# A change to a kernel

A Trainium2 kernel in raw Bass. Each change is traced through the code before it is run; then its result is given, and at the end why.

## The inputs

From the reference program:

~~~python
D_MODEL = 1024
BATCH = 1
SEQ = 256
DEPTH = 2
DEC_BATCH = 8
DEC_SEQ = 1
PAST_LEN = 256
PAGE_SIZE = 128
D_MIX = D_MODEL
HEAD_DIM = 64
GROUP_W = D_MIX // 4
C_A = GROUP_W
CONV_A_W = 31
H_B = GROUP_W // HEAD_DIM
DV_B = HEAD_DIM
DK_B = HEAD_DIM // 2
GLA_RANK = 16
GLA_TAU = 16.0
GLA_CHUNK = 64
C_C = GROUP_W
CONV_C_W = 3
H_D = GROUP_W // HEAD_DIM
DH_D = HEAD_DIM
Q_BLOCK = 128
FORGET_BIAS_INIT = 3.0
D_FF = ((8 * D_MODEL // 3 + 127) // 128) * 128
EPS = 1e-6
NEG_INF = -1e30
OFF_A = 0
N_A = 2 * C_A
OFF_B = OFF_A + N_A
N_B = 2 * H_B * DK_B + 2 * H_B * DV_B + GLA_RANK
OFF_C = OFF_B + N_B
N_C = 3 * C_C
OFF_D = OFF_C + N_C
N_D = 3 * H_D * DH_D + H_D
N_IN = OFF_D + N_D
kernel_name = 'hymba_style_conformer_gla_shortconv_fox_decoder_step'
F32 = jnp.float32
~~~

The reference program's inputs, by name, type and shape:

~~~text
x_prompt: float32 [1, 256, 1024]
x_sample: float32 [8, 1, 1024]
state_conv_a: float32 [2, 8, 30, 256]
state_gla: float32 [2, 8, 4, 32, 64]
state_conv_c: float32 [2, 8, 2, 256]
cache_k: float32 [2, 20, 128, 4, 64]
cache_v: float32 [2, 20, 128, 4, 64]
cache_logf: float32 [2, 20, 128, 4]
page_table: int32 [8, 2]
ffn1_pre_g: float32 [2, 1024]
ffn1_post_g: float32 [2, 1024]
ffn1_w_gate: float32 [2, 1024, 2816]
ffn1_w_up: float32 [2, 1024, 2816]
ffn1_w_down: float32 [2, 2816, 1024]
mix_pre_g: float32 [2, 1024]
mix_post_g: float32 [2, 1024]
w_in: float32 [2, 1024, 2836]
w_out: float32 [2, 1024, 1024]
a_conv_w: float32 [2, 31, 256]
a_conv_b: float32 [2, 256]
a_ln_g: float32 [2, 256]
a_ln_b: float32 [2, 256]
b_gate_w2: float32 [2, 16, 128]
b_gate_b: float32 [2, 128]
b_out_norm_g: float32 [2, 256]
c_conv_w: float32 [2, 3, 256]
d_forget_b: float32 [2, 4]
ffn2_pre_g: float32 [2, 1024]
ffn2_post_g: float32 [2, 1024]
ffn2_w_gate: float32 [2, 1024, 2816]
ffn2_w_up: float32 [2, 1024, 2816]
ffn2_w_down: float32 [2, 2816, 1024]
~~~

## The kernel

This version passes the check below. Parts that the changes do not touch are left out, as marked.

~~~python
from contextlib import ExitStack
import concourse.bass as bass
from concourse import mybir
F32 = mybir.dt.float32
F32R = mybir.dt.float32r
I32 = mybir.dt.int32
ALU = mybir.AluOpType
ACT = mybir.ActivationFunctionType
AX = mybir.AxisListType
P = 128
L = 2
D = 1024
TP, TD = 256, 8
NT = TP + TD
KD = D // P
FF = 2816
KF = FF // P
NPOOL, PAGE, NPAGES = 20, 128, 2
EPS = 1e-6
LN_HALF = -0.6931471805599453
TAPS_A, TAPS_C = 31, 3
H = 4
DK, DV, CH = 32, 64, 64
GLA_TAU = 16.0
COLS = KD * P
ALR, FG, BQ, BK, AV, AG, BG, BV, DQ, DKK, DVV, CB, CC, CX = 0, 1, 2, 3, 4, 6, 8, 10, 12, 14, 16, 18, 19, 20
# ... lines 27 to 43 left out
for _n, _w in (("ident", 128), ("ones", TP), ("blk", 128), ("tri", 3 * P), ("lvm", 7 * CH), ("rst", TP),
               ("hv", H * DV), ("hvt", 2 * P), ("sel", H * P), ("heads", 2 * P), ("dec", TD)):
# ... lines 46 to 49 left out
YB, YC, YD, YA = 0, 2, 4, 6
# ... lines 51 to 56 left out
INIT = {"split_done": RING, "unit_done": RING, "gu_read": 4, "y_scaled": 2, "silu_ready": 2, "act_ready": 2, "act_lo": 2,
        "hg_hi": 8, "h_sq": 8, "h_acc": 9, "hg_ready": 8, "y_acc": 1, "y_sum": 1, "stored": 1}
def decoder_kernel(nc, ins, outs, per, tally):
    with ExitStack() as ctx:
        def sb(name, shape, dt=F32, scope=ctx):
            return scope.enter_context(nc.sbuf_tensor(name, shape, dt))
# ... lines 63 to 78 left out
        y_acc = sb("y_acc", [P, NT])
        h_acc = sb("h_acc", [P, NT])
# ... lines 81 to 83 left out
        with ExitStack() as scope:
            act_hi = sb("act_hi", [P, KF, NT], F32R, scope)
            act_lo = sb("act_lo", [P, KF, NT], F32R, scope)
            gate_s = sb("gate_s", [P, 2, NT], F32, scope)
            up_s = sb("up_s", [P, 2, NT], F32, scope)
            silu_s = sb("silu_s", [P, 2, NT], F32, scope)
            act_s = sb("act_s", [P, 2, NT], F32, scope)
        proj = sb("proj", [P, 24, NT])
        ym_hi = sb("ym_hi", [P, KD, NT], F32R)
        ym_lo = sb("ym_lo", [P, KD, NT], F32R)
        lv = sb("lv", [P, 6, TP])
        lvf = lv[:, :, :].rearrange("p a b -> p (a b)")
        o_sq = lvf[:, 0:2 * NT].rearrange("p (a b) -> p a b", a=2)
# ... lines 97 to 106 stand in the diff
        a_prod = smT_flat[:, 0:2 * TD * TAPS_A].rearrange("p (c b t) -> p c b t", c=2, b=TD)
        lft = ln_t[0:H, :]
        vtok = sb("vtok", [P, 2, TP])
        kdt = sb("kdt", [P, 2, P])
        state = sb("state", [P, H, H * DV])
        v_diag = state[:, :, :].rearrange("p a (b v) -> p (a b) v", v=DV)
        st_tmp = sb("st_tmp", [P, TD, DV])
# ... lines 114 to 127 left out
        st = sb("st", [P, TD, DV])
        lfp = sb("lfp", [H * TD, TP])
        lfn = sb("lfn", [H * TD, 1])
        pages = sb("pages", [P, 16, TP])
        table = sb("table", [1, TD * NPAGES], I32)
        z_pad = lvf[:, 2 * NT:2 * NT + 2 * (TP + 2)].rearrange("p (a b) -> p a b", a=2)
        a_part, a_term = (y_acc, h_acc), (rs_y, ln_t)
        la, bc = z_t[:, 0, :], z_t[:, 1, :]
        soft, eb = h_sq[:, 0, :], h_sq[:, 1, :]
# ... lines 137 to 144 stand in the diff
        landed = [ctx.enter_context(nc.semaphore(f"landed{i}")) for i in range(RING)]
        x_in = [ctx.enter_context(nc.semaphore(f"x_in{k}")) for k in range(KD)]
        setup = ctx.enter_context(nc.semaphore("setup"))
        started = ctx.enter_context(nc.semaphore("started"))
        def sig(name, times=1, n=1):
            tally[name] = tally.get(name, 0) + n * times
            return S[name], n
# ... lines 152 to 154 left out
        def const(name, cols, part=P):
            return con[0:part, CON[name]:CON[name] + cols]
        ident, ones, blk = const("ident", P), const("ones", P), const("blk", P)
# ... lines 158 to 189 left out
        def round_unit(eng, lead, reps):
# ... lines 191 to 193 left out
            eng.activation(w_hi[:, slot, 0:w], raw[:, slot, 0:w], ACT.Copy).then_inc(*sig("hi_ready", reps))
# ... lines 195 to 201 left out
        def multiply_unit(eng, out, slot, x_hi, x_lo, tiles, k0, first, last, reps, ready=None):
            for k in range(tiles):
# ... lines 204 to 208 left out
                mm = eng.matmul(out, a_lo, x_hi[:, k0 + k, :], start=False, stop=(last and k == tiles - 1))
            mm.then_inc(*sig("unit_done", reps))
        def unit_bank(n):
            return ub[n if n < 4 else n % 2]
        def multiply_first(eng, l, phase, x_hi, x_lo, banks, widths, ready, count):
            for k in range(KD):
                for s in range(GROUP):
# ... lines 216 to 224 left out
                    mm = eng.matmul(out, a_lo, x_hi[:, k, :], start=False, stop=k == KD - 1)
                    if k == KD - 1:
                        mm.then_inc(*sig("unit_done"))
        block = ctx.enter_context(nc.Block())
        @block.sync
        def _(sp):
# ... lines 231 to 241 left out
            def load_past(l, s):
                def load(dst, src):
                    sp.dma_start(dst, ins[src][bass.ds(l, 1)].rearrange("a p c -> p (a c)")).then_inc(*sig("past", n=16))
                if s < TD * NPAGES:
# ... lines 246 to 251 left out
                    sp.dma_start(pages[:, s, :], ins["cache_k"][bass.ds(page, 1)].rearrange("a p c -> p (a c)"))\
                      .then_inc(*sig("keys_in", n=16))
# ... lines 254 to 268 left out
            def store_states(l, part):
# ... lines 270 to 279 left out
                if part == 2:
                    sp.wait_ge(*at(l, "b_S", 3))
# ... lines 282 to 320 left out
        def _(pe):
            def feed_forward(l, q):
                f = q // 2
                gu, dn = f"gu{f}", f"dn{f}"
                def gate_up(i, s, reps):
# ... lines 326 to 328 left out
                    multiply_unit(pe, ub[s][:, 0:NT], s, hg_hi, hg_lo, KD, 0, True, True, reps)
                pe.wait_ge(*at(l, "gu_read", f * 44))
                multiply_first(pe, l, gu, hg_hi, hg_lo, ub, [P] * GROUP, "hg_ready", 8 * (q - 1))
                pe.wait_ge(setup, 16 * 3)
                pe.wait_ge(*at(l, "h_acc", 9 * q))
                pe.matmul(NORM, ones, h_acc[:, :], start=True, stop=True).then_inc(*sig("h_sum"))
# ... lines 335 to 339 left out
                def down(i, s, reps):
# ... lines 341 to 344 left out
                    multiply_unit(pe, ub[s // 3 % 2][:, 0:NT], s % RING, act_hi, act_lo, DN_TILES[part], 8 * part,
                                  part == 0, part == 2, reps,
                                  ready=(lambda k: pe.wait_ge(*at(l, "act_lo", f * 22 + k + 1))) if s < 3 and reps == 1 else None)
# ... lines 348 to 352 left out
            def output_norm(l, q):
                pe.wait_ge(*at(l, "y_acc", 8 * q + 8))
                pe.matmul(NORM, ones, y_acc[:, :], start=True, stop=False)
# ... lines 356 to 358 left out
            def keep_warm(times):
                for _ in range(times):
                    pe.matmul(mb[0][:, 0:TP], ones, const("ones", TP), start=True, stop=True)
            def after(l, **counts):
                pe.wait_ge(setup, 16 * 3)
                for name, k in counts.items():
                    pe.wait_ge(*at(l, name, k))
            def rows(i):
# ... lines 367 to 382 stand in the diff
                    for j in range(2):
                        mm = pe.transpose(bank[:, (2 * g + j) * P:(2 * g + j + 1) * P], src[:, j, g * P:(g + 1) * P], ident)
# ... lines 385 to 399 stand in the diff
                    mm = pe.matmul(ub[2 + c % 2][:, (c // 2) * TP:(c // 2 + 1) * TP], kdt[rows(c % 2), c // 2, :], vtok[rows(c % 2), c // 2, :],
# ... lines 401 to 408 stand in the diff
                        if c:
                            pe.matmul(out, state[:, c - 1, j * P:(j + 1) * P], qe[:, c * CH:(c + 1) * CH], start=True, stop=False)
                        for i in range(2):
                            h = 2 * j + i
                            mm = pe.matmul(out[rows(i), :], vtok[rows(c % 2), c // 2, h * DV:(h + 1) * DV],
                                           scores[rows(c % 2), (c // 2 * H + h) * CH:(c // 2 * H + h + 1) * CH], start=c == 0, stop=True)
                mm.then_inc(*sig("b_o"))
                after(l, b_prod=1)
                for b in range(TD):
                    for i in range(2):
                        mm = pe.matmul(mb[2][rows(i), 2 * b:2 * b + 2], st_tmp[:, b, :], const("hv", H * DV)[:, i * DV::2 * DV], start=True, stop=True)
                mm.then_inc(*sig("b_od"))
            def gla_norm(l):
                after(l, b_osq=1, d_sm=2)
                for j in range(2):
                    mm = pe.matmul(mb[j][:, 0:NT], blk, o_sq[:, j, :], start=True, stop=True)
                mm.then_inc(*sig("b_gn"))
            def conv_sum(l):
                after(l, a_all=2, a_db=1, d_sm=4)
                for c in range(2):
                    mm = pe.matmul(ub[2][:, 0:NT], ones, ymix[:, YA + c, :], start=c == 0, stop=c == 1)
                mm.then_inc(*sig("a_sum"))
            def conv_var(l):
                after(l, a_sq=1)
                for c in range(2):
                    mm = pe.matmul(ub[3][:, 0:NT], ones, a_sqr[:, c, :], start=c == 0, stop=c == 1)
                mm.then_inc(*sig("a_var"))
            def fox_scores(l, h):
                after(l, d_qm=2, d_cf=2, proj=16, b_og=3)
                for out, q0, n in ((fox_bank[h][:, 0:P], 0, P), (fox_bank[h][:, P:3 * P], P, TP)):
                    pe.matmul(out, qm[:, h, q0:q0 + P], proj[:, DKK + h // 2, 0:n], start=True, stop=False)
                    mm = pe.matmul(out, const("sel", H * P, H)[:, h * P:(h + 1) * P], cf[:, 0:n], start=False, stop=True)
                mm.then_inc(*sig("d_sc"))
            def fox_transposes(l, h):
# ... lines 443 to 445 left out
                for i in range(3):
                    mm = pe.transpose(mb[h % 2][:, i * P:(i + 1) * P], sm[:, h, i * P:(i + 1) * P], ident)
                mm.then_inc(*sig("d_pT"))
            def fox_outputs(l):
                after(l, d_pt=4, d_vt=1)
                for h in range(H):
                    out = mb[2][rows(h % 2), h // 2 * TP:(h // 2 + 1) * TP]
                    pe.matmul(out, vtok[:, 0, h * DV:(h + 1) * DV], smT[:, h, 0:TP], start=True, stop=False)
# ... lines 454 to 460 stand in the diff
                        for g in range(NPAGES):
                            mm = pe.matmul(out[:, g, 2 * j:2 * j + 2, 4 * group + b], pages[:, (4 * group + b) * NPAGES + g, j * P:(j + 1) * P],
                                           qm[:, 2 * j:2 * j + 2, TP + 4 * group + b], start=True, stop=True)
                mm.then_inc(*sig("d_dsc"))
            def decode_new(l):
                after(l, d_pm=2, d_scs=1)
                pe.matmul(mb[3][0:32, 320:321], pm[:, :, :].rearrange("p h b -> p (h b)"), ones[:, 0:1], start=True, stop=True)\
                  .then_inc(*sig("d_new"))
            def decode_transposes(l):
                after(l, d_scs=1)
                for g in range(NPAGES):
                    mm = pe.transpose(mb[3][0:32, 64 + g * P:64 + (g + 1) * P], sct[:, 32 * g:32 * (g + 1)], ident)
                mm.then_inc(*sig("d_dT"))
            def decode_back(l):
                after(l, d_dp=2)
                for g in range(NPAGES):
                    pe.transpose(mb[3][:, 384 + 32 * g:384 + 32 * (g + 1)], sd[:, g * PAGE:(g + 1) * PAGE], ident[0:32, 0:32])
                for j in range(2):
                    mm = pe.matmul(mb[3][:, 480 + TD * j:480 + TD * (j + 1)], const("heads", 2 * P, 32)[:, j * P:(j + 1) * P], p_new[:, :],
                                   start=True, stop=True)
                mm.then_inc(*sig("d_dpT"))
            def decode_outputs(l, sequences):
                after(l, d_ptd=1, **{"values_in0" if sequences[-1] < 4 else "values_in1": 128})
                for b in sequences:
                    for j in range(2):
                        col = 448 + (j * TD + b) * 2
                        for g in range(NPAGES):
                            mm = pe.matmul(mb[3][:, col:col + 2], pages[:, b * NPAGES + g, j * P:(j + 1) * P],
                                           ptd[:, g, 2 * j:2 * j + 2, b], start=g == 0, stop=g == 1)
                mm.then_inc(*sig("d_dpv"))
            def mix(l, n):
                if n == 4:
                    after(l, proj=1)
                    pe.matmul(mb[2][:, 0:NT], par[0:16, PAR["wa2"]:PAR["wa2"] + P], proj[0:16, ALR, :], start=True, stop=True).then_inc(*sig("b_z"))
# ... lines 495 to 529 left out
            def mixer(l):
                multiply_first(pe, l, "in", hg_hi, hg_lo, ub, IN_WIDTH, "hg_ready", 0)
                pe.wait_ge(*at(l, "h_acc", 9))
                pe.matmul(NORM, ones, h_acc[:, :], start=True, stop=True).then_inc(*sig("h_sum"))
# ... lines 534 to 553 left out
        def _(act):
            def input_tile(l, q, k, gain):
                act.activation(hg_hi[:, k, :], resid[:, k, :], ACT.Copy, scale=gain[:, k:k + 1]).then_inc(*sig("hg_hi"))
                if k >= 2:
                    act.wait_ge(*at(l, "h_acc", 9 * q + k))
                act.activation(h_sq[:, k % 2, :], resid[:, k, :], ACT.Square).then_inc(*sig("h_sq"))
            def output_tile(l, q, n, bank, b, reps):
                act.wait_ge(*at(l, "y_acc", 8 * q + n))
# ... lines 562 to 580 left out
            def feed_forward(l, q):
# ... lines 582 to 596 left out
                def round_act(j, b, reps):
                    act.wait_ge(*at(l, "act_ready", f * 22 + j + 1))
                    act.activation(tile_of(act_hi, j), act_s[:, b, :], ACT.Copy).then_inc(*sig("act_hi", reps))
# ... lines 600 to 602 left out
                def down(i, s, reps, lead):
                    round_unit(act, lead, reps)
                    if s % 3 == 2:
                        n, b = i * 4 + s // 3, s // 3 % 2
                        act.wait_ge(S["unit_done"], l * UNITS + PHASES[dn][0] + i * 12 + s + 1 + RING)
                        output_tile(l, q, n, ub[b], b, reps)
                steps(act, dn, l, down, 12)
                boundary(l, q)
            def after(l, **counts):
                for name, k in counts.items():
                    act.wait_ge(*at(l, name, k))
            def rows(i):
                return slice(CH * i, CH * (i + 1))
# ... lines 616 to 621 left out
            def level_decays(l, i):
                after(l, b_D=2 * i if i < 7 else 13)
                if i >= 3:
                    after(l, b_kt=i - 2, b_qbl=i - 2)
                act.activation(lv[:, 2 + i % 2, :], lv[:, i % 2, :], ACT.Exp, scale=1 / GLA_TAU).then_inc(*sig("b_E"))
            def mix(l, n):
                if n == 5:
                    after(l, b_z=1)
                    softplus(l, soft[:, :], mb[2][:, 0:NT], par[:, PAR["ba"]:PAR["ba"] + 1], "b_sp")
# ... lines 631 to 633 left out
                if n == 4:
                    after(l, proj=3)
                    act.activation(proj[:, BQ, :], proj[:, BQ, :], ACT.Copy, scale=DK ** -0.5).then_inc(*sig("b_qs"))
                if n == 6:
                    after(l, b_bc=2)
                    act.activation(eb[:, :], bc[:, :], ACT.Exp, scale=1 / GLA_TAU).then_inc(*sig("b_eb"))
# ... lines 640 to 642 left out
                if n == 10:
                    act.preload_act_table(ACT.Sigmoid)
                    after(l, proj=10)
                    act.activation(proj[:, AG:AG + 2, :], proj[:, AG:AG + 2, :], ACT.Sigmoid).then_inc(*sig("a_sg"))
                    act.activation(sg[:, :, :], proj[:, BG:BG + 2, :], ACT.Sigmoid).then_inc(*sig("b_sg"))
# ... lines 648 to 656 stand in the diff
                        act.activation(qm[rows(i), i::2, :], proj[rows(i), DQ:DQ + 2, :], ACT.Copy).then_inc(*sig("d_qm"))
                if n == 16:
                    after(l, d_dsc=2)
                    act.activation(sct[:, :], mb[3][:, 0:64], ACT.Copy).then_inc(*sig("d_scs"))
                if n == 17:
                    after(l, b_o=1)
                    o = ymix[:, YB:YB + 2, 0:TP].rearrange("p j (g c t) -> p j g c t", g=2, c=2)
                    for c in range(2):
                        act.activation(o[:, :, :, c, :].rearrange("p j g t -> p g j t"), mb[c][:, 0:TP].rearrange("p (g j t) -> p g j t", g=2, j=2),
                                       ACT.Copy).then_inc(*sig("b_og"))
                    after(l, b_od=1)
                    act.activation(ymix[:, YB:YB + 2, TP:NT], mb[2][:, 0:16].rearrange("p (b j) -> p j b", j=2), ACT.Copy).then_inc(*sig("b_og"))
# ... lines 669 to 671 left out
                if n == 20:
                    after(l, d_vT=1)
                    act.activation(vtok[:, :, :].rearrange("p a b -> p (a b)"), mb[2][:, :], ACT.Copy).then_inc(*sig("d_vt"))
# ... lines 675 to 677 left out
                if n == 21:
                    after(l, d_dpT=1)
                    act.activation(ptd[:, :, :, :].rearrange("p g h b -> p (g h b)"), mb[3][:, 384:448], ACT.Copy).then_inc(*sig("d_ptd"))
                    after(l, b_gn=1)
                    for j in range(2):
                        act.activation(o_rs[:, j, :], mb[j][:, 0:NT], ACT.Ln, bias=biases[:, 0:1], scale=1.0 / DV).then_inc(*sig("b_rs"))
# ... lines 684 to 687 left out
                    for h in range(H):
                        for b, part in ((0, slice(0, P)), (1, slice(P, 3 * P))):
# ... lines 690 to 697 left out
                if n == 23:
                    after(l, a_var=1)
                    act.activation(a_rs[:, :], ub[3][:, 0:NT], ACT.Ln, bias=biases[:, 0:1], scale=1.0 / 256).then_inc(*sig("a_rsd"))
# ... lines 701 to 704 left out
                    act.activation(ymix[:, YD:YD + 2, 0:TP], mb[2][:, :].rearrange("p (a b) -> p a b", a=2), ACT.Copy).then_inc(*sig("d_y"))
# ... lines 706 to 709 left out
            def round_mixed(l, first):
                after(l, **{YB: dict(b_y=1), YA: dict(a_y=2), YD: dict(d_y=1, d_dy=2), YC: dict(c_y=1, c_y1=1)}[first])
                for k in (first, first + 1):
                    act.activation(ym_hi[:, k, :], ymix[:, k, :], ACT.Copy).then_inc(*sig("ym_hi"))
            def probabilities(l, h):
                after(l, d_pT=h + 1)
                act.activation(smT[:, h, :], mb[h % 2][:, 0:3 * P], ACT.Copy).then_inc(*sig("d_pt"))
# ... lines 717 to 735 left out
            for k in range(KD):
# ... lines 737 to 739 left out
                act.activation(hg_hi[:, k, :], resid[:, k, :], ACT.Copy, scale=gain0[:, k:k + 1]).then_inc(S["hg_hi"], 1)
                if k >= 2:
                    act.wait_ge(S["h_acc"], k)
# ... lines 743 to 749 left out
        def _(dve):
# ... lines 751 to 754 left out
            def boundary(l, q):
                dve.wait_ge(*at(l, "ry_ready", 2 * q + 2))
                for k in range(KD + 2):
# ... lines 758 to 762 left out
                    if 1 <= k <= KD:
                        dve.wait_ge(*at(l, "z_ready", 8 * q + k))
                        dve.tensor_tensor(resid[:, k - 1, :], resid[:, k - 1, :], z_t[:, (k - 1) % 2, :], ALU.add)\
# ... lines 766 to 768 left out
            def feed_forward(l, q):
                f = q // 2
                gu, dn = f"gu{f}", f"dn{f}"
                def gate_up(i, s, reps, lead):
# ... lines 773 to 776 left out
                    if s % 2:
                        dve.wait_ge(S["unit_done"], l * UNITS + PHASES[gu][0] + i * 4 + s + RING)
                        dve.wait_ge(*at(l, "silu_ready", f * 22 + j - 1))
                        dve.tensor_tensor(gate_s[:, b, :], ub[s - 1][:, 0:NT], rs_h[:, :], ALU.mult)\
                           .then_inc(*sig("gu_read", reps))
                        dve.wait_ge(S["unit_done"], l * UNITS + PHASES[gu][0] + i * 4 + s + 1 + RING)
                        dve.wait_ge(*at(l, "act_ready", f * 22 + j - 1))
                        dve.tensor_tensor(up_s[:, b, :], ub[s][:, 0:NT], rs_h[:, :], ALU.mult)\
# ... lines 785 to 788 left out
            def after(l, **counts):
                for name, k in counts.items():
                    dve.wait_ge(*at(l, name, k))
            def log_sigmoid(l, out, x, bias, minus, name):
                dve.tensor_scalar(out, x, bias, 0.0, ALU.add, ALU.min).then_inc(*sig(name))
                after(l, **{name: 1})
                dve.tensor_tensor(out, out, minus, ALU.subtract).then_inc(*sig(name))
            def level_exponents(l, i):
                if i >= 3:
                    after(l, b_E=i - 2)
                out = lv[:, i % 2, :]
                if i == 7:
                    b, out = (t.rearrange("p (n m) -> p n m", m=CH) for t in (bc[:, 0:TP], out))
                    dve.tensor_tensor(out, b[:, :, CH - 1:CH].to_broadcast([P, TP // CH, CH]), b, ALU.subtract).then_inc(*sig("b_D"))
                    return
                m = LEVELS[i]
                b, out = (t.rearrange("p (n two m) -> p n two m", two=2, m=m) for t in (bc[:, 0:TP], out))
                mid = b[:, :, 0, m - 1:m].to_broadcast([P, TP // (2 * m), m])
                dve.tensor_tensor(out[:, :, 0, :], mid, b[:, :, 0, :], ALU.subtract).then_inc(*sig("b_D"))
                dve.tensor_tensor(out[:, :, 1, :], b[:, :, 1, :], mid, ALU.subtract).then_inc(*sig("b_D"))
# ... lines 809 to 826 stand in the diff
                        k = 2 * t + c
                        y, x, w = ymix[:, YA + c, 0:TP], a_pad[:, c, t:t + TP], par[:, PAR["acw"] + c * TAPS_A + t:PAR["acw"] + c * TAPS_A + t + 1]
                        if t == 0:
                            dve.tensor_scalar(y, x, w, par[:, PAR["acb"] + c:PAR["acb"] + c + 1], ALU.mult, ALU.add).then_inc(*sig("a_tap"))
                        else:
                            after(l, a_tap=k - 1)
                            dve.scalar_tensor_tensor(y, x, w, y, ALU.mult, ALU.add).then_inc(*sig("a_tap"))
            def mix(l, n):
                if n == 5:
                    after(l, b_z=1, b_sp=3)
                    log_sigmoid(l, la[:, :], mb[2][:, 0:NT], par[:, PAR["ba"]:PAR["ba"] + 1], soft[:, :], "b_la")
                    after(l, b_la=2)
                    dve.tensor_tensor_scan(bc[:, 0:TP], const("rst", TP), la[:, 0:TP], 0.0, ALU.mult, ALU.add).then_inc(*sig("b_bc"))
# ... lines 840 to 843 left out
                if n == 8:
# ... lines 845 to 847 left out
                    dve.tensor_tensor_scan(cf[:, 0:TP], const("ones", TP, H), lf[:, 0:TP], 0.0, ALU.mult, ALU.add).then_inc(*sig("d_cf"))
# ... lines 849 to 858 left out
                if n == 15:
                    after(l, b_kv=1, b_vb=1)
                    for c in range(2):
                        dve.tensor_tensor(state[:, c::2, :], ub[2 + c][:, :].rearrange("p (g v) -> p g v", g=2),
                                          const("hv", H * DV).unsqueeze(1).to_broadcast([P, 2, H * DV]), ALU.mult).then_inc(*sig("b_kvm"))
                    after(l, b_kvm=2)
                    for c in range(1, 4):
                        if c > 1:
# ... lines 867 to 873 stand in the diff
                    dve.tensor_tensor(st_tmp[:, :, :], st[:, :, :], proj[:, BQ, TP:NT].unsqueeze(2).to_broadcast([P, TD, DV]), ALU.mult)\
                       .then_inc(*sig("b_prod"))
                if n == 16:
                    after(l, past=PAST, lfn_in=16)
                    dve.tensor_tensor_scan(tail[:, :], const("ones", TP, H * TD), lfp[:, :], 0.0, ALU.mult, ALU.add).then_inc(*sig("d_ct"))
                    after(l, d_ct=1)
                    dve.tensor_tensor(dstat[:, 0:1], tail[:, TP - 1:TP], lfn[:, :], ALU.add).then_inc(*sig("d_ct"))
                    after(l, d_ct=2)
                    dve.tensor_scalar(tail[:, :], tail[:, :], -1.0, dstat[:, 0:1], ALU.mult, ALU.add).then_inc(*sig("d_ct"))
                if n == 18:
                    after(l, a_dp=2)
                    dve.tensor_reduce(ymix[:, YA:YA + 2, TP:NT], a_prod[:, :, :, :], AX.X, ALU.add).then_inc(*sig("a_dr"))
                    after(l, a_dr=1)
                    dve.tensor_tensor(ymix[:, YA:YA + 2, TP:NT], ymix[:, YA:YA + 2, TP:NT],
                                      par[:, PAR["acb"]:PAR["acb"] + 2].unsqueeze(2).to_broadcast([P, 2, TD]), ALU.add).then_inc(*sig("a_db"))
# ... lines 889 to 895 left out
                if n == 18:
                    after(l, d_dT=1, d_new=1, d_ct=3)
                    dve.scalar_tensor_tensor(sd[:, 0:TP], mb[3][0:H * TD, 64:64 + TP], DV ** -0.5, tail[:, :], ALU.mult, ALU.add).then_inc(*sig("d_ds"))
                    dve.tensor_scalar(sd[:, TP:TP + 1], mb[3][0:H * TD, 320:321], DV ** -0.5, None, ALU.mult).then_inc(*sig("d_ds"))
                    after(l, d_ds=2)
                    dve.tensor_reduce(dstat[:, 1:2], sd[:, :], AX.X, ALU.max, negate=True).then_inc(*sig("d_dmx"))
                if n == 19:
# ... lines 903 to 907 left out
                    dve.tensor_scalar(p_new[:, :], const("dec", TD, H * TD), sd[:, TP:TP + 1], None, ALU.mult).then_inc(*sig("d_dp"))
                if n in TAPS:
                    conv_taps(l, *TAPS[n])
                if n == 20:
                    after(l, a_tap=2 * A_DVE, a_ptap=2 * (TAPS_A - A_DVE))
                    for c in range(2):
                        dve.tensor_tensor(ymix[:, YA + c, 0:TP], ymix[:, YA + c, 0:TP], a_part[c][:, 0:TP], ALU.add).then_inc(*sig("a_all"))
                if n == 21:
# ... lines 916 to 924 left out
                    for b, part in ((0, slice(0, P)), (1, slice(P, 3 * P))):
                        dve.tensor_tensor(sm[:, :, part], sm[:, :, part],
                                          stats[:, 2, b * H:(b + 1) * H].unsqueeze(2).to_broadcast([P, H, P * (b + 1)]), ALU.mult).then_inc(*sig("d_pn"))
                if n == 22:
                    rest_mixed(l, YB)
                    after(l, a_sum=1)
                    for c in range(2):
                        dve.scalar_tensor_tensor(ymix[:, YA + c, :], ub[2][:, 0:NT], -1.0 / 256, ymix[:, YA + c, :], ALU.mult, ALU.add)\
                           .then_inc(*sig("a_cen"))
                if n == 24:
                    after(l, a_rsd=2)
                    dve.tensor_tensor(ymix[:, YA:YA + 2, :], ymix[:, YA:YA + 2, :], a_rs[:, :].unsqueeze(1).to_broadcast([P, 2, NT]), ALU.mult)\
# ... lines 937 to 944 left out
                    for t in range(TAPS_C):
                        for y_t, z_t1 in ((y[:, 0:TP], z[:, t:t + TP]), (y[:, TP:NT], z_dec[:, 1, :, t])):
                            if t == 0:
                                dve.tensor_scalar(y_t, z_t1, w[t], None, ALU.mult).then_inc(*sig("c_t1"))
                            else:
                                dve.scalar_tensor_tensor(y_t, z_t1, w[t], y_t, ALU.mult, ALU.add).then_inc(*sig("c_t1"))
# ... lines 951 to 953 left out
                    dve.tensor_tensor(d_tmp[:, :].rearrange("p (j b) -> p j b", j=2), mb[3][:, 480:496].rearrange("p (j b) -> p j b", j=2),
                                      proj[:, DVV:DVV + 2, TP:NT], ALU.mult).then_inc(*sig("d_dt"))
                    after(l, d_dt=1)
                    for i in range(2):
                        r = slice(CH * i, CH * (i + 1))
                        dve.tensor_tensor(ymix[r, YD:YD + 2, TP:NT], mb[3][r, 448 + i:480:2].rearrange("p (j b) -> p j b", j=2),
                                          d_tmp[r, :].rearrange("p (j b) -> p j b", j=2), ALU.add).then_inc(*sig("d_dy"))
# ... lines 961 to 965 left out
            def biased(l, h):
                after(l, d_sc=h + 1)
                dve.scalar_tensor_tensor(sm[:, h, :], fox_bank[h][:, 0:3 * P], DV ** -0.5, const("tri", 3 * P), ALU.mult, ALU.add).then_inc(*sig("d_sm"))
            def mixer(l):
                def evacuate(n):
                    m = IN_WIDTH[n]
                    dve.wait_ge(S["unit_done"], l * UNITS + PHASES["in"][0] + n + 1 + RING)
                    dve.tensor_tensor(proj[0:m, n, :], unit_bank(n)[0:m, 0:NT], rs_h[0:m, :], ALU.mult).then_inc(*sig("proj"))
                def inp(i, s, reps, lead):
# ... lines 975 to 980 stand in the diff
                steps(dve, "in", l, inp, 24)
                evacuate(23)
                mix(l, 24)
                for first in range(2, KD, 2):
                    rest_mixed(l, first)
# ... lines 986 to 1005 left out
        def _(pool):
            def output_squares(l, q):
                pool.wait_ge(*at(l, "y_sum", q))
                pool.tensor_tensor(y_acc[:, :], con[:, 0:NT], con[:, 0:NT], ALU.subtract).then_inc(*sig("y_acc"))
                for n in range(KD - 1):
                    pool.wait_ge(*at(l, "y_sq", 8 * q + n + 1))
                    pool.wait_ge(*at(l, "y_acc", 8 * q + n + 1))
                    pool.tensor_tensor(y_acc[:, :], y_acc[:, :], y_sq[:, n % 2, :], ALU.add).then_inc(*sig("y_acc"))
            def input_squares(l, q):
                pool.wait_ge(*at(l, "h_sum", q + 1))
                pool.tensor_tensor(h_acc[:, :], con[:, 0:NT], con[:, 0:NT], ALU.subtract).then_inc(*sig("h_acc"))
                for k in range(KD):
                    pool.wait_ge(*at(l, "h_sq", 8 * q + k + 1))
                    pool.wait_ge(*at(l, "h_acc", 9 * q + k + 1))
                    pool.tensor_tensor(h_acc[:, :], h_acc[:, :], h_sq[:, k % 2, :], ALU.add).then_inc(*sig("h_acc"))
            def feed_forward(l, q):
                f = q // 2
                def product(j, b, reps):
                    pool.wait_ge(*at(l, "gu_read", f * 44 + 2 * j + 2))
                    pool.wait_ge(*at(l, "silu_ready", f * 22 + j + 1))
                    pool.wait_ge(*at(l, "act_lo", f * 22 + j - 1))
                    pool.tensor_tensor(act_s[:, b, :], silu_s[:, b, :], up_s[:, b, :], ALU.mult).then_inc(*sig("act_ready", reps))
                def rest(j, b, reps):
                    pool.wait_ge(*at(l, "act_hi", f * 22 + j + 1))
                    pool.tensor_tensor(tile_of(act_lo, j), act_s[:, b, :], tile_of(act_hi, j).bitcast(F32), ALU.subtract)\
                        .then_inc(*sig("act_lo", reps))
# ... lines 1032 to 1041 left out
            def after(l, **counts):
                for name, k in counts.items():
                    pool.wait_ge(*at(l, name, k))
            def mix(l, n):
                if n == 0:
                    pool.wait_ge(setup, 16 * 3)
                    pool.wait_ge(S["unit_done"], l * UNITS + PHASES["in"][0] + RING)
                    after(l, stored=0)
                    zero = con[:, 0:2 * (TAPS_A - 1)].rearrange("p (a b) -> p a b", a=2)
                    pool.tensor_tensor(a_pad[:, :, 0:TAPS_A - 1], zero, zero, ALU.subtract).then_inc(*sig("a_z"))
# ... lines 1052 to 1069 stand in the diff
                    pool.tensor_tensor(a_dec[:, :, :, TAPS_A - 1], proj[:, AV:AV + 2, TP:NT], proj[:, AG:AG + 2, TP:NT], ALU.mult)\
                        .then_inc(*sig("a_in"))
                if n == 12:
                    after(l, proj=12, b_eb=1)
                    for j in range(2):
                        pool.tensor_tensor(v_diag[:, j * TD:(j + 1) * TD, :], proj[:, BV + j, TP:NT].unsqueeze(2).to_broadcast([P, TD, DV]),
                                           const("lvm", CH).unsqueeze(1).to_broadcast([P, TD, CH]), ALU.mult).then_inc(*sig("b_vx"))
                    pool.tensor_tensor(st[:, :, :], st[:, :, :], eb[:, TP:NT].unsqueeze(2).to_broadcast([P, TD, DV]), ALU.mult).then_inc(*sig("b_sde"))
                    after(l, b_sg=1)
                    pool.tensor_tensor(sg[:, :, :], sg[:, :, :], proj[:, BG:BG + 2, :], ALU.mult).then_inc(*sig("b_gs"))
                if n == 14:
                    after(l, b_kvd=1, b_sde=1)
                    pool.tensor_tensor(st[:, :, :], st[:, :, :], st_tmp[:, :, :], ALU.add).then_inc(*sig("b_sd"))
                    after(l, a_in=2)
                    for c in range(2):
                        pool.tensor_tensor(a_prod[:, c, :, :], a_dec[:, c, :, :],
                                           par[:, PAR["acw"] + c * TAPS_A:PAR["acw"] + (c + 1) * TAPS_A].unsqueeze(1).to_broadcast([P, TD, TAPS_A]),
                                           ALU.mult).then_inc(*sig("a_dp"))
                if n in (13, 15, 17):
                    first = A_DVE + (n - 13) // 2 * (TAPS_A - A_DVE) // 3
                    for t in range(first, A_DVE + ((n - 13) // 2 + 1) * (TAPS_A - A_DVE) // 3):
                        done = 2 * (t - A_DVE)
                        for c in range(2):
                            x = a_pad[:, c, t:t + TP]
                            w = par[:, PAR["acw"] + c * TAPS_A + t:PAR["acw"] + c * TAPS_A + t + 1].to_broadcast([P, TP])
# ... lines 1095 to 1101 left out
                        if t > A_DVE:
                            for c in range(2):
                                after(l, a_pmul=done - 1 + c)
                                pool.tensor_tensor(a_part[c][:, 0:TP], a_part[c][:, 0:TP], a_term[c][:, 0:TP], ALU.add).then_inc(*sig("a_ptap"))
                if n == 16:
                    after(l, d_qm=2, proj=16)
                    for j in range(2):
                        pool.tensor_tensor(pm[:, 2 * j:2 * j + 2, :], qm[:, 2 * j:2 * j + 2, TP:NT],
                                           proj[:, DKK + j, TP:NT].unsqueeze(1).to_broadcast([P, 2, TD]), ALU.mult).then_inc(*sig("d_pm"))
                if n == 24:
                    short_conv(l)
            def short_conv(l):
# ... lines 1114 to 1120 left out
                for t in range(TAPS_C):
                    out = c_tmp if t else y
                    w = par[:, PAR["ccw"] + t:PAR["ccw"] + t + 1]
                    pool.tensor_tensor(out[:, 0:TP], z[:, t:t + TP], w.to_broadcast([P, TP]), ALU.mult).then_inc(*sig("c_t"))
                    pool.tensor_tensor(out[:, TP:NT], z_dec[:, 0, :, t], w.to_broadcast([P, TD]), ALU.mult).then_inc(*sig("c_t"))
                    done += 2
                    if t:
                        after(l, c_t=done)
                        pool.tensor_tensor(y, y, c_tmp, ALU.add).then_inc(*sig("c_t"))
# ... lines 1130 to 1134 left out
            pool.memset(h_acc[:, :], 0.0).then_inc(S["h_acc"], 1)
            for k in range(KD):
                pool.wait_ge(S["h_sq"], k + 1)
                pool.wait_ge(S["h_acc"], k + 1)
                pool.tensor_tensor(h_acc[:, :], h_acc[:, :], h_sq[:, k % 2, :], ALU.add).then_inc(S["h_acc"], 1)
# ... lines 1140 to 1146 left out
OUTS = {"h": (P, KD, NT), "kv": (L, P, 4 * NT), "pf": (L, H, TP), "sf": (L, H * TD, 1), "sb": (L, P, TD * DV), "pc": (L, P, 2, 2),
        "pa": (L, P, 2, TAPS_A - 1), "sa": (L, P, 2 * TD * TAPS_A), "sc": (L, P, 2 * TD * TAPS_C)}
for _h in range(H):
    OUTS[f"pb{_h}"] = (L, DK, DV)
def states_in(a, g):
    import numpy as np
    f = np.ascontiguousarray
    for n, taps in (("a", TAPS_A), ("c", TAPS_C)):
        rows = np.zeros((L, P, 2, TD, taps), np.float32)
        rows[..., 0:taps - 1] = g[f"state_conv_{n}"].reshape(L, TD, taps - 1, 2, P).transpose(0, 4, 3, 1, 2)
        a[f"state_{n}"] = rows.reshape(L, P, 2 * TD * taps)
    a["state_b"] = f(g["state_gla"].transpose(0, 2, 3, 1, 4)).reshape(L, P, TD * DV)
    a["cache_k"] = f(g["cache_k"].reshape(L * NPOOL, PAGE, 2, P).transpose(0, 3, 2, 1)).reshape(L * NPOOL, P, 2 * PAGE)
    a["cache_v"] = f(g["cache_v"]).reshape(L * NPOOL, PAGE, H * DV)
    a["cache_f"] = f(g["cache_logf"].transpose(0, 1, 3, 2)).reshape(L * NPOOL, H, PAGE)
    a["table"] = f(g["page_table"]).reshape(1, TD * NPAGES)
def results(r):
    import numpy as np
    h = r["h"].transpose(2, 1, 0).reshape(NT, D)
    kv = r["kv"].reshape(L, P, 2, 2, NT).transpose(2, 0, 4, 3, 1).reshape(2, L, NT, H, DV)
    rows = {n: r["s" + n].reshape(L, P, 2, TD, taps)[..., 1:] for n, taps in (("a", TAPS_A), ("c", TAPS_C))}
    pa, pc = (r[n].transpose(0, 3, 2, 1).reshape(L, 1, -1, 2 * P) for n in ("pa", "pc"))
    sa, sc = (rows[n].transpose(0, 3, 4, 2, 1).reshape(L, TD, -1, 2 * P) for n in ("a", "c"))
    pb = np.stack([r[f"pb{i}"] for i in range(H)], 1).reshape(L, 1, H, DK, DV)
    sb = r["sb"].reshape(L, H, DK, TD, DV).transpose(0, 3, 1, 2, 4)
# ... lines 1172 to 1179 left out
PERS = {
    "past": 304, "keys_in": 256, "stored": 192, "lfn_in": 16, "values_in0": 128, "values_in1": 128, "unit_done":
    168, "h_sum": 3, "y_sum": 3, "b_z": 1, "b_sc": 7, "b_vT": 1, "b_kdT": 1, "b_vb": 1, "b_kv": 1, "d_dsc": 2,
    "b_o": 1, "b_od": 1, "d_new": 1, "d_dT": 1, "d_sc": 4, "d_vT": 1, "b_gn": 1, "d_dpT": 1, "d_dpv": 2,
    "a_sum": 1, "d_pT": 4, "a_var": 1, "d_o": 1, "hi_ready": 168, "rh_ready": 6, "silu_ready": 44, "act_hi": 44,
    "y_sq": 24, "y_scaled": 24, "ry_ready": 6, "hg_hi": 24, "h_sq": 24, "b_qs": 1, "b_sp": 3, "b_eb": 1, "b_E":
    7, "d_sp": 3, "a_sg": 1, "b_sg": 1, "b_vt": 1, "b_kdt": 1, "d_qm": 2, "d_scs": 1, "b_og": 3, "b_osq": 1,
# ... lines 1187 to 1196 stand in the diff
def packed(a, k, n):
    import numpy as np
    return np.ascontiguousarray(a.reshape(L, k, P, n, P).transpose(0, 3, 2, 1, 4)).reshape(L * n, P, k * P)
def kernel(**inputs):
    import numpy as np
# ... lines 1202 to 1214 left out
    rows = [order[t - t % 2] + t % 2 for t in range(KD)]
    a["w_out"] = packed(g["w_out"].reshape(L, KD, P, D)[:, rows].reshape(L, D, D), KD, KD)
    w = g["w_in"]
    off_b, off_c, off_d = 512, 512 + 784, 512 + 784 + 768
    at = {ALR: off_b + 768, FG: off_d + 768, BQ: off_b, BK: off_b + 128, AV: 0, AV + 1: 128, AG: 256, AG + 1: 384,
          BG: off_b + 512, BG + 1: off_b + 640, BV: off_b + 256, BV + 1: off_b + 384}
# ... lines 1221 to 1251 left out
    def const(name, x):
        con[0:x.shape[0], CON[name]:CON[name] + x.shape[1]] = x
# ... lines 1254 to 1279 left out
~~~

## The check

Each version is built for the chip and then run in the instruction-level simulator with its race detector on. The run must end, and the outputs must be finite and agree with the reference within bounds. A version can fail by a data race, a semaphore race, a deadlock, NaN or inf, wrong values, a read of memory that it has not written, or a refusal by the build. The simulator fills memory that was never written with NaN and refuses most reads of bytes that still belong to an earlier tile. The race detector takes semaphore waits and drains, with what follows from them, as order. Queue order serves between TensorE's matmuls and transposes, except in the row-tile case below; on another engine it does not order a compute instruction's write after an earlier compute instruction's read, whatever the distance. It also counts as data races, when nothing orders them, two engines on one PSUM bank and 32-partition quadrant, reads included; two matmuls from different row tiles of one tiling mode into one bank and quadrant; and two Pool instructions in which different Q7 cores both read or both write the same 16 partitions, the cores being counted from each operand's start partition. A wait on an engine's compute instruction covers its earlier compute instructions. Most reads of SBUF or PSUM bytes last written under another tensor's name are refused, padding included.

## Change 1, to the kernel above

~~~diff
--- before.py
+++ after.py
@@ -97,10 +97,9 @@
         o_rs = lvf[:, 2 * NT:4 * NT].rearrange("p (a b) -> p a b", a=2)
         c_tmp = lvf[:, 0:NT]
         with ExitStack() as scope:
-            q_heads = sb("q_heads", [P, H, TP], F32, scope)
-            q_lv = sb("q_lv", [P, H, TP], F32, scope)
+            q_lv = sb("q_lv", [P, 2, TP], F32, scope)
+            qe = sb("qe", [P, TP], F32, scope)
             scores = sb("scores", [P, 512], F32, scope)
-            level = sb("level", [P, 512], F32, scope)
         sm = sb("sm", [P, H, 3 * P])
         smT = sb("smT", [P, H, 3 * P])
         smT_flat = smT[:, :, :].rearrange("p a b -> p (a b)")
@@ -137,8 +136,11 @@
         a_rs = h_sq[:, 0, :]
         a_sqr = sg
         lf, cf = y_sq[0:H, 0, :], y_sq[0:H, 1, :]
-        ub = [ctx.enter_context(nc.psum_tensor(f"ub{i}", [P, 512], F32)) for i in range(4)]
-        mb = [ctx.enter_context(nc.psum_tensor(f"mb{i}", [P, 512], F32)) for i in range(4, 8)]
+        ub = [ctx.enter_context(nc.psum_tensor(f"ub{i}", [P, 512], F32)) for i in range(2)]
+        quad = ctx.enter_context(nc.psum_tensor("quad", [P, H * 512], F32))
+        ub += [quad[:, h * 512:(h + 1) * 512] for h in range(2)]
+        mb = [quad[:, h * 512:(h + 1) * 512] for h in range(2, 4)]
+        mb += [ctx.enter_context(nc.psum_tensor(f"mb{i}", [P, 512], F32)) for i in range(6, 8)]
         NORM = mb[3][:, 0:NT]
         fox_bank = (mb[0], mb[1], ub[2], ub[3])
         S = {n: ctx.enter_context(nc.semaphore(n)) for n in per}
@@ -367,16 +369,18 @@
                 return slice(CH * i, CH * (i + 1))
             def gla_level(l, i):
                 if i == 0:
-                    after(l, b_qb0=1)
-                    k_in, q_in = proj[:, BK, :], q_heads
+                    after(l, b_qs=1)
+                    k_in, q_in = proj[:, BK, :], proj[:, BQ, :]
                 else:
                     after(l, b_kt=i, b_qbl=i)
-                    k_in, q_in = lv[:, 4 + i % 2, :], q_lv
-                if i >= 2:
-                    after(l, b_msk=i - 1)
+                    k_in, q_in = lv[:, 4 + i % 2, :], q_lv[:, i % 2, :]
+                if i >= 1:
+                    after(l, b_msk=i)
                 for c in range(4):
-                    mm = pe.matmul(ub[2 + i % 2][rows(c % 2), (c // 2) * TP:(c // 2 + 1) * TP], k_in[:, c * CH:(c + 1) * CH],
-                                   q_in[:, :, c * CH:(c + 1) * CH], start=True, stop=True)
+                    for h in range(H):
+                        r, col = slice(DK * h, DK * (h + 1)), h * 512 + c // 2 * CH
+                        mm = pe.matmul(quad[rows(c % 2), col:col + CH], k_in[r, c * CH:(c + 1) * CH], q_in[r, c * CH:(c + 1) * CH],
+                                       start=True, stop=True)
                 mm.then_inc(*sig("b_sc"))
             def transposes(bank, src, name):
                 for g in range(2):
@@ -385,15 +389,15 @@
                 mm.then_inc(*sig(name))
             def gla_tokens(l):
                 after(l, proj=12)
-                transposes(mb[0], proj[:, BV:BV + 2, :], "b_vT")
+                transposes(mb[2], proj[:, BV:BV + 2, :], "b_vT")
                 after(l, b_kt=7)
                 for g in range(2):
-                    mm = pe.transpose(mb[1][:, g * P:(g + 1) * P], lv[:, 5, g * P:(g + 1) * P], ident)
+                    mm = pe.transpose(mb[3][:, g * P:(g + 1) * P], lv[:, 5, g * P:(g + 1) * P], ident)
                 mm.then_inc(*sig("b_kdT"))
             def gla_updates(l):
-                after(l, b_vx=2)
+                after(l, b_vx=2, b_msk=7)
                 for j in range(2):
-                    mm = pe.matmul(mb[2][:, :], const("hvt", P * 2)[:, j * P:(j + 1) * P], v_diag[:, j * TD:(j + 1) * TD, :], start=j == 0, stop=j == 1)
+                    mm = pe.matmul(mb[0][:, :], const("hvt", P * 2)[:, j * P:(j + 1) * P], v_diag[:, j * TD:(j + 1) * TD, :], start=j == 0, stop=j == 1)
                 mm.then_inc(*sig("b_vb"))
                 after(l, b_vt=1, b_kdt=1, b_msk=7)
                 for c in range(4):
@@ -401,8 +405,7 @@
                                    start=True, stop=True)
                 mm.then_inc(*sig("b_kv"))
             def gla_outputs(l):
-                after(l, b_S=3, b_asc=6, b_qe=1)
-                qe = proj[:, BQ, :]
+                after(l, b_S=3, b_kvd=1, b_msk=7, b_qe=1)
                 for c in (1, 0, 3, 2):
                     for j in range(2):
                         out = mb[c % 2][:, (c // 2 * 2 + j) * CH:(c // 2 * 2 + j + 1) * CH]
@@ -454,7 +457,7 @@
                     mm = pe.matmul(out[:, P:TP], vtok[:, 1, h * DV:(h + 1) * DV], smT[:, h, TP:3 * P], start=False, stop=True)
                 mm.then_inc(*sig("d_o"))
             def decode_scores(l, group):
-                after(l, d_qm=2, keys_in=256)
+                after(l, d_qm=2, keys_in=256, b_kdt=1)
                 out = mb[3][:, 0:64].rearrange("p (g h b) -> p g h b", g=NPAGES, h=H)
                 for b in range(4):
                     for j in range(2):
@@ -648,9 +651,9 @@
                     act.preload_act_table_set("natural_log_exp_and_others")
                 if n == 14:
                     after(l, b_vT=1)
-                    act.activation(vtok[:, :, :].rearrange("p a b -> p (a b)"), mb[0][:, :], ACT.Copy).then_inc(*sig("b_vt"))
+                    act.activation(vtok[:, :, :].rearrange("p a b -> p (a b)"), mb[2][:, :], ACT.Copy).then_inc(*sig("b_vt"))
                     after(l, b_kdT=1)
-                    act.activation(kdt[:, :, :].rearrange("p a b -> p (a b)"), mb[1][:, 0:TP], ACT.Copy).then_inc(*sig("b_kdt"))
+                    act.activation(kdt[:, :, :].rearrange("p a b -> p (a b)"), mb[3][:, 0:TP], ACT.Copy).then_inc(*sig("b_kdt"))
                 if n == 14:
                     after(l, proj=14, d_qz=1)
                     for i in range(2):
@@ -809,18 +812,18 @@
             def level_keys(l, i):
                 after(l, b_E=i, proj=4)
                 if i >= 3:
-                    after(l, b_sc=i - 1)
+                    after(l, b_sc=i - 1, b_msk=i - 2)
                 dve.tensor_tensor(lv[:, 4 + i % 2, :], proj[:, BK, 0:TP], lv[:, 2 + i % 2, :], ALU.mult).then_inc(*sig("b_kt"))
             def level_mask(l, i):
-                after(l, b_sc=i + 1)
-                if i >= 2:
-                    after(l, b_asc=i - 1)
-                out = (level if i else scores)[:, :].rearrange("p (a t) -> p a t", t=CH)
-                mask = const("lvm", 7 * CH)[:, i * CH:(i + 1) * CH].unsqueeze(1).to_broadcast([P, 8, CH])
-                dve.tensor_tensor(out, ub[2 + i % 2][:, :].rearrange("p (a t) -> p a t", t=CH), mask, ALU.mult).then_inc(*sig("b_msk"))
-                if i:
-                    after(l, b_msk=i + 1)
-                    dve.tensor_tensor(scores[:, :], scores[:, :], level[:, :], ALU.add).then_inc(*sig("b_asc"))
+                if i == 0:
+                    after(l, b_sc=1)
+                found = quad[:, :].rearrange("p (h x) -> p h x", h=H)[:, :, 0:P].rearrange("p h (g t) -> p g h t", g=2)
+                out = scores[:, :].rearrange("p (g h t) -> p g h t", g=2, h=H)
+                mask = const("lvm", 7 * CH)[:, i * CH:(i + 1) * CH].unsqueeze(1).unsqueeze(1).to_broadcast([P, 2, H, CH])
+                if i == 0:
+                    dve.tensor_tensor(out, found, mask, ALU.mult).then_inc(*sig("b_msk"))
+                else:
+                    dve.copy_predicated(out, mask.bitcast(I32), found).then_inc(*sig("b_msk"))
             def conv_taps(l, first, last):
                 for t in range(first, last):
                     for c in range(2):
@@ -867,7 +870,7 @@
                             after(l, b_S=c - 1)
                         dve.scalar_tensor_tensor(state[:, c, :], state[:, c - 1, :], eb[:, (c + 1) * CH - 1:(c + 1) * CH], state[:, c, :],
                                                  ALU.mult, ALU.add).then_inc(*sig("b_S"))
-                    dve.tensor_tensor(st_tmp[:, :, :], mb[2][:, :].rearrange("p (b v) -> p b v", v=DV),
+                    dve.tensor_tensor(st_tmp[:, :, :], mb[0][:, :].rearrange("p (b v) -> p b v", v=DV),
                                       proj[:, BK, TP:NT].unsqueeze(2).to_broadcast([P, TD, DV]), ALU.mult).then_inc(*sig("b_kvd"))
                 if n == 16:
                     after(l, b_sd=1)
@@ -975,6 +978,8 @@
                     rest_unit(dve, lead, reps)
                     if s == 1:
                         dve.wait_ge(*at(l, "rh_ready", 4))
+                    if s == 13:
+                        after(l, b_sc=7, b_msk=6)
                     if s >= 1:
                         evacuate(s - 1)
                     mix(l, s)
@@ -1052,18 +1057,14 @@
                     zero = con[:, 0:H * NT].rearrange("p (a b) -> p a b", a=H)
                     pool.tensor_tensor(qm[:, :, :], zero, zero, ALU.subtract).then_inc(*sig("d_qz"))
                 if n == 4:
-                    after(l, b_qs=1)
-                    pool.tensor_tensor(q_heads[:, :, :], proj[:, BQ, 0:TP].unsqueeze(1).to_broadcast([P, H, TP]),
-                                       const("hv", H * DV)[:, ::DV].unsqueeze(2).to_broadcast([P, H, TP]), ALU.mult).then_inc(*sig("b_qb0"))
-                    after(l, b_eb=1, b_qb0=1)
-                    pool.tensor_tensor(proj[:, BQ, 0:TP], proj[:, BQ, 0:TP], eb[:, 0:TP], ALU.mult).then_inc(*sig("b_qe"))
+                    after(l, b_qs=1, b_eb=1)
+                    pool.tensor_tensor(qe[:, :], proj[:, BQ, 0:TP], eb[:, 0:TP], ALU.mult).then_inc(*sig("b_qe"))
                 if 6 <= n <= 11:
                     i = n - 5
                     after(l, b_E=i)
-                    if i >= 2:
-                        after(l, b_sc=i)
-                    pool.tensor_tensor(q_lv[:, :, :], q_heads[:, :, :], lv[:, 2 + i % 2, :].unsqueeze(1).to_broadcast([P, H, TP]), ALU.mult)\
-                        .then_inc(*sig("b_qbl"))
+                    if i >= 3:
+                        after(l, b_sc=i - 1)
+                    pool.tensor_tensor(q_lv[:, i % 2, :], proj[:, BQ, 0:TP], lv[:, 2 + i % 2, :], ALU.mult).then_inc(*sig("b_qbl"))
                 if n == 10:
                     after(l, a_sg=1, past=PAST)
                     pool.tensor_tensor(a_pad[:, :, TAPS_A - 1:], proj[:, AV:AV + 2, 0:TP], proj[:, AG:AG + 2, 0:TP], ALU.mult).then_inc(*sig("a_in"))
@@ -1187,10 +1188,10 @@
     "d_dex": 1, "d_vt": 1, "d_ptd": 1, "b_rs": 4, "d_ex": 8, "ym_hi": 8, "a_sq": 1, "d_pt": 4, "a_rsd": 2,
     "d_y": 1, "a_y": 2, "split_done": 168, "par_ready": 1, "gu_read": 88, "z_ready": 24, "h_ready": 24,
     "hg_ready": 24, "proj": 24, "b_la": 2, "b_bc": 2, "b_D": 13, "b_kt": 7, "b_msk": 7, "d_lf": 2, "d_cf": 2,
-    "b_asc": 6, "a_tap": 40, "b_kvm": 2, "b_S": 3, "b_kvd": 1, "b_prod": 1, "d_ct": 3, "a_dr": 1, "a_db": 1,
+    "a_tap": 40, "b_kvm": 2, "b_S": 3, "b_kvd": 1, "b_prod": 1, "d_ct": 3, "a_dr": 1, "a_db": 1,
     "d_ds": 2, "d_dmx": 1, "d_sm": 4, "d_dri": 1, "d_dp": 2, "d_mx": 2, "a_all": 2, "b_t": 2, "b_y": 1, "d_ri":
     1, "d_pn": 2, "ym_ready": 8, "a_cen": 2, "a_nrm": 1, "c_z1": 3, "c_t1": 6, "c_y1": 1, "d_dt": 1, "d_dy": 2,
-    "act_ready": 44, "act_lo": 44, "y_acc": 24, "h_acc": 27, "a_z": 1, "d_qz": 1, "b_qb0": 1, "b_qe": 1,
+    "act_ready": 44, "act_lo": 44, "y_acc": 24, "h_acc": 27, "a_z": 1, "d_qz": 1, "b_qe": 1,
     "b_qbl": 6, "a_in": 2, "b_vx": 2, "b_sde": 1, "b_gs": 1, "a_ptap": 22, "a_pmul": 20, "b_sd": 1, "a_dp": 2,
     "d_pm": 2, "c_z": 3, "c_t": 8, "c_y": 1
 }
~~~

### Trace

**Step 1. The hunks.**
- Allocation: `q_heads` and `level` go; `q_lv` becomes `[P,2,TP]` (2048 B), `qe` is new (1024 B), `scores` keeps 2048 B. The scope is closed before `sm` and `smT`.
- PSUM: `quad` spans four banks; `ub[2]`, `ub[3]`, `mb[0]`, `mb[1]` become views of it.
- `gla_level`: 16 matmuls with K=32, head h into bank h of `quad`; waits `b_qs`, `b_msk=i`.
- `gla_tokens`: transposes move to `mb[2]`, `mb[3]`. `gla_updates`: product moves to `mb[0]`, with `b_msk=7` before it.
- `gla_outputs`: waits `b_kvd=1, b_msk=7`; `qe` is the new buffer.
- `decode_scores`: adds `b_kdt=1`. ACT copies read `mb[2]`, `mb[3]`.
- `level_keys`: adds `b_msk=i-2`. `level_mask`: waits only for i=0, then `copy_predicated`. `b_kvd` reads `mb[0]`. `inp` waits at s=13.
- Pool: `b_qb0` goes; `qe` and `q_lv` are written separately. `PERS` loses `b_asc` and `b_qb0`.

**Step 2. Overlay.** `sm` is 4·384·4 = 6144 B and `smT` the same. The old scope was 4096+4096+2048+2048 = 12288 B, equal to both; the new one is 5120 B, so the peak does not grow. `q_lv` lies at 0–2048, `qe` at 2048–3072, `scores` at 3072–5120, all under `sm`. Can `sm` be written while `scores` or `qe` is still read? `biased` writes `sm` after `d_sc=h+1`; `fox_scores` waits `b_og=3`; the ACT copies giving `b_og` wait `b_o=1`, which sits on the last matmul of the loop over the chunks in `gla_outputs`, behind every read of `scores` and `qe`. That closes it. `a_prod` starts in `smT`, at 6144, past all three buffers.

First reads under each name: mask 0 writes every column of `scores`, `qe` is written whole, and each `q_lv` half is written before its level. The names are fresh at each read.

**Step 3. PSUM layout.** Two banks, then 8 KiB, then two banks: eight in total. Head h of chunk c goes to column `h*512 + c//2*CH`, at most 128 columns into bank h, so each output stays in one bank. Do different row tiles meet in one bank? Row tile 32h writes only bank h, for every c and every level, so none do. Start partitions 0/32/64/96 for the operands and 0/64 for the output are those the Trainium skill's TensorE page lists. Chunks c=0 and c=2 share bank and quadrant with `start=True`; each is a complete group, and clearing the bits leaves data alone, so nothing is lost.

**Step 4. Values.** Before, `q_heads` masked each head's 32 rows and K was 128; now K=32 selects the same rows. `found` is permuted to `p g h t`, and `scores` is `(g h t)`, matching the reader's `(c // 2 * H + h) * CH`. Mask 0 multiplies, giving zeros off its pattern; later masks overwrite selected places instead of adding. These agree if the level masks are disjoint 0/1 patterns. The lines that fill `lvm` are left out; its seven dyadic levels fit that form. Nonzero float bits are a nonzero int32.

Legality: the instruction has one PSUM input (`found`), one SBUF mask and an SBUF output, all starting at partition 0, with three free dims. The PSUM page's two-PSUM-inputs ban is not met.

**Step 5. Who orders mask i after level i?** For i≥1, `level_mask` has no wait. `level_keys(j)` waits `b_sc=j-1, b_msk=j-2`. With j=i+2 these are `b_sc=i+1, b_msk=i`: exactly what mask i needs, namely scores of level i landed and mask i-1 written. Trips: keys 3 gives `b_sc=2, b_msk=1` for mask 1; keys 5 gives `b_sc=4, b_msk=3` for mask 3; keys 7 gives `b_sc=6, b_msk=5` for mask 5. Mask 6 has `s == 13: after(l, b_sc=7, b_msk=6)`, and mask 0 has its own `b_sc=1`. The DVE lines that place keys and mask in `mix` are left out. The pairing requires keys i+2 ahead of mask i, which the constants fit at every trip.

**Step 6. The reverse direction.** Level i overwrites all four banks that mask i-1 reads; `after(l, b_msk=i)` comes before its matmuls. `q_lv[:, i % 2]` is rewritten for i≥3 after `b_sc=i-1`, so level i-2 has finished: i=3 waits `b_sc=2`, i=6 waits `b_sc=5`. ACT reuses `lv` halves behind `b_qbl=i-2`, still signalled. Pool starts at partition 0 throughout, so each core keeps its partitions.

**Step 7. Could the single buffer deadlock?** The cycle is level i → mask i → level i+1. Mask i needs level i and mask i-1; keys i+2 need level i and mask i-1. No member waits on its own successor. At s=13 DVE waits for level 6 before `evacuate(12)`. Unit 14 reuses `ub[0]` and needs that evacuation, so level 6 must be queued on PE before unit 14. Its inputs are available earlier: `b_qbl=6` from Pool's n=11, and `b_msk=6` from DVE before s=13. PE's call lines are left out; no printed line puts level 6 so late.

**Step 8. Level 0.** It reads `proj[:, BK, :]` (index 3) and writes `ub[3]`, so it needs `proj=4`, while `b_qs` brings only `proj=3`. The removed `b_qb0` followed `b_qs` on Pool and carried no printed `proj=4` either. Unit 6 reusing `ub[0]` needs unit 4 evacuated, `proj=5`; a call from there on is covered. The call site is left out. No certain fault is printed.

**Step 9. Moved banks.** `mb[2]` was last read by softplus and `log_sigmoid` at n=5; `b_vT` waits `proj=12`, a later DVE instruction, and DVE had waited `b_sp=3`. `mb[3]` held the norm, consumed before `rh_ready`, which DVE awaits at s=1. `decode_scores` overwrites kdT only after `b_kdt=1`. `b_od` writes `mb[2]` later in PE's program than `gla_updates`' `b_vt=1`. In `mb[0]`, the product waits `b_msk=7`, and the outputs overwrite it after `b_kvd=1`, whose DVE instruction follows the waits on `b_kv`, `b_vb`, `b_kvm` and `b_S`; there is no cycle. `keep_warm` also writes `mb[0]`; its calls are left out.

**Step 10. Weighing.** No printed line yields a certain failure. The riskiest new access is `copy_predicated` reading `quad` with no wait of its own; it is closed by `after(l, b_sc=i - 1, b_msk=i - 2)` in `level_keys` and the s=13 wait, with counts exact at every trip. If the unseen order differs, a data race would be met first, ahead of a deadlock at s=13. The forecast is a pass.

Verdict before the run: it passes the check (chance of passing: 77 in 100).

### Result

The version passed the check. It also gave the right result on a Trainium2 chip.

## Why change 1 passed

A near version failed with a data race:

~~~text
PsumBankConflict: PSUM bank conflict (core 0): PE WRITE(quad) and the earlier DVE READ(quad) both use PSUM bank 2, partitions 0-31, and nothing orders them: the earlier instruction is DVE instruction #181 and engine PE is only synchronized with DVE instructions through #175.
Prior Instruction I-8090 : DVE TensorTensor wait:S[b_sc]>=R[DVE_tmp_8067] out=[dt.float32@scores_set:[[512, 128], [1, 512]]] in=[dt.float32@quad_set:[[2048, 128], [64, 2], [512, 4], [1, 64]], dt.float32@con_set+896:[[2888, 128], [0, 2], [0, 4], [1, 64]]] op=AluOpType.mult  update:S[b_msk]++1
[cut]
~~~

From that version to this one (the hunks that bear on the fault; 4 others are left out):

~~~diff
--- before.py
+++ after.py
@@ -375,9 +375,9 @@
                     after(l, b_kt=i, b_qbl=i)
                     k_in, q_in = lv[:, 4 + i % 2, :], q_lv[:, i % 2, :]
-                if i >= 2:
-                    after(l, b_msk=i - 1)
+                if i >= 1:
+                    after(l, b_msk=i)
                 for c in range(4):
                     for h in range(H):
-                        r, col = slice(DK * h, DK * (h + 1)), h * 512 + i % 2 * P + c // 2 * CH
+                        r, col = slice(DK * h, DK * (h + 1)), h * 512 + c // 2 * CH
                         mm = pe.matmul(quad[rows(c % 2), col:col + CH], k_in[r, c * CH:(c + 1) * CH], q_in[r, c * CH:(c + 1) * CH],
                                        start=True, stop=True)
@@ -813,12 +813,10 @@
                 after(l, b_E=i, proj=4)
                 if i >= 3:
-                    after(l, b_sc=i - 1)
+                    after(l, b_sc=i - 1, b_msk=i - 2)
                 dve.tensor_tensor(lv[:, 4 + i % 2, :], proj[:, BK, 0:TP], lv[:, 2 + i % 2, :], ALU.mult).then_inc(*sig("b_kt"))
             def level_mask(l, i):
-                after(l, b_sc=i + 1)
-                if i:
-                    after(l, b_msk=i)
-                at_i = i % 2 * P
-                found = quad[:, :].rearrange("p (h x) -> p h x", h=H)[:, :, at_i:at_i + P].rearrange("p h (g t) -> p g h t", g=2)
+                if i == 0:
+                    after(l, b_sc=1)
+                found = quad[:, :].rearrange("p (h x) -> p h x", h=H)[:, :, 0:P].rearrange("p h (g t) -> p g h t", g=2)
                 out = scores[:, :].rearrange("p (g h t) -> p g h t", g=2, h=H)
                 mask = const("lvm", 7 * CH)[:, i * CH:(i + 1) * CH].unsqueeze(1).unsqueeze(1).to_broadcast([P, 2, H, CH])
~~~

All four heads of every GLA level now land in the same four banks of `quad`, and each mask reads all four. The old kernel alternated `ub[2 + i % 2]`, so level 1 wrote a different bank from the one mask 0 was reading. That protection is gone. Its replacement is `if i >= 1: after(l, b_msk=i)` in `gla_level`: level i starts only after mask i-1 has completed.

The near version alternated only columns, `i % 2 * P`, inside the same bank, and waited `b_msk=i - 1` from `i >= 2`, so level 1 waited on no mask. The message names the earlier access: a DVE multiply into `scores` that reads `quad` and updates `b_msk`, which is mask 0. The PE write is likely level 1, because level 2 already waited `b_msk=1` there. Disjoint columns do not help: the PSUM page says a different address in the same bank and quadrant still collides, and the message applies that rule.

In the other direction, masks 1 to 5 have no wait of their own. `after(l, b_sc=i - 1, b_msk=i - 2)` in `level_keys`, taken two levels ahead, gives exactly the counts they need. The calls that order keys before masks are not printed. This version also gave the right result on the chip.

The trace in hindsight. Step 6 decided it: level i overwrites the banks mask i-1 reads, and `after(l, b_msk=i)` precedes its matmuls; the near run shows the failure without that wait. Step 5's counts recount correctly: keys 3, 5 and 7 give `b_sc` 2, 4 and 6 with `b_msk` 1, 3 and 5.

Steps 5, 7 and 8 rested on left-out calls in `mix`, step 4 on the left-out filling of `lvm`, and step 9 on the left-out `keep_warm` calls. The pass settles for this build that the unseen order produces no reported race or hang, and that overwriting by mask agrees within the bounds. The chip run adds a right result there. Neither shows the unseen lines themselves.

To carry over. When a change replaces alternating PSUM banks by a shared bank, check that each matmul group waits for the previous reader of that bank and quadrant to complete, since alternating columns within the bank does not separate the engines.
